# A change to a kernel

A Trainium2 kernel in Tile. Each change is traced through the code before it is run; then its result is given, and at the end why.

## The inputs

From the reference program:

~~~python
D_MODEL = 1024
BATCH = 1
SEQ = 256
DEPTH = 2
GRID_W = 64
CTX_LEN = 256
RET_HEADS = 4
RET_HD = 128
RET_W = RET_HEADS * RET_HD
RET_CHUNK = 128
RET_GN_EPS = 1e-5
NA_HEADS = 8
NA_HD = 64
NA_W = NA_HEADS * NA_HD
NA_KR_MAX = 8
NA_KC = 16
MIX_W = RET_W + NA_W
IN_W = 4 * RET_W + 3 * NA_W
RWKV_HD = 64
RWKV_HEADS = D_MODEL // RWKV_HD
DECAY_LORA = 64
AAA_LORA = 64
GATE_LORA = 160
RWKV_GN_EPS = 64e-5
FFN_HIDDEN = 2816
N_EXPERTS = 8
TOP_K = 2
EXPERT_HIDDEN = 3584
N_EVEN = (DEPTH + 1) // 2
N_ODD = DEPTH // 2
ROPE_BASE = 10000.0
NORM_EPS = 1e-6
F32 = jnp.float32
kernel_name = 'hybrid_retention_natten_rwkv7_moe_dit'
~~~

The reference program's inputs, by name, type and shape:

~~~text
x: float32 [1, 256, 1024]
c: float32 [1, 1024]
ctx: float32 [1, 256, 1024]
c_ctx: float32 [1024]
ada_w: float32 [2, 1024, 6144]
ada_b: float32 [2, 6144]
norm_mix_w: float32 [2, 1024]
norm_ffn_w: float32 [2, 1024]
ev_w_in: float32 [1, 1024, 3584]
ev_ret_decay_f: float32 [1, 4]
ev_ret_decay_b: float32 [1, 4]
ev_ret_gn_w: float32 [1, 512]
ev_na_qn_w: float32 [1, 64]
ev_na_kn_w: float32 [1, 64]
ev_na_rpb: float32 [1, 8, 15, 31]
ev_w_out: float32 [1, 1024, 1024]
ev_ffn_w13: float32 [1, 1024, 5632]
ev_ffn_w2: float32 [1, 2816, 1024]
od_mu: float32 [1, 6, 1024]
od_w_rkv: float32 [1, 3, 1024, 1024]
od_w0: float32 [1, 2, 1024]
od_w1: float32 [1, 2, 1024, 64]
od_w2: float32 [1, 2, 64, 1024]
od_a0: float32 [1, 2, 1024]
od_a1: float32 [1, 2, 1024, 64]
od_a2: float32 [1, 2, 64, 1024]
od_g1: float32 [1, 1024, 160]
od_g2: float32 [1, 160, 1024]
od_k_k: float32 [1, 1024]
od_k_a: float32 [1, 1024]
od_r_k: float32 [1, 1024]
od_ln_w: float32 [1, 1024]
od_ln_b: float32 [1, 1024]
od_w_o: float32 [1, 1024, 1024]
od_router: float32 [1, 1024, 8]
od_moe_w13: float32 [1, 8, 1024, 7168]
od_moe_w2: float32 [1, 8, 3584, 1024]
~~~

## The kernel

This version passes the check below. Parts that the changes do not touch are left out, as marked.

~~~python
from contextlib import ExitStack
import concourse.bass as bass
import concourse.tile as tile
from concourse import mybir
from concourse._compat import with_exitstack
F32 = mybir.dt.float32
F32R = mybir.dt.float32r
BF16 = mybir.dt.bfloat16
I32 = mybir.dt.int32
AF = mybir.ActivationFunctionType
ALU = mybir.AluOpType
AX = mybir.AxisListType
PSUM = bass.MemoryType.PSUM
D = 1024
KC = 8
ADA_PE = (4, 5, 6)
NTOK = 512
LAT = 256
FFC = 22
NE = 8
EH = 3584
# ... lines 22 to 28 stand in the diff
VOFF, NV = {}, 0
for _n, _w in _VCOLS:
    VOFF[_n] = NV
    NV += _w
_CCOLS = [("ident", 128), ("blkones", 128), ("iota", 128), ("tri", 128), ("mask", 256), ("reset", 512),
          ("tokcol", 8)]
COFF, NC_A = {}, 0
# ... lines 36 to 43 left out
class Plan:
    def __init__(self, bufs):
        self.bufs, self.units, self.count = bufs, [], {}
        self.written, self.readers, self.users = {}, {}, {}
    def new(self, tag):
        n = self.count[tag] = self.count.get(tag, -1) + 1
        return tag, n
    def add(self, eng, cost, fn, r=(), w=(), mb=0, after=()):
# ... lines 52 to 62 left out
        for x in (*r, *w):
            if x[0] in self.bufs:
                assert self.count[x[0]] - x[1] < self.bufs[x[0]], x
                old = x[1] - self.bufs[x[0]]
                while old >= 0 and (x[0], old) not in self.users:
# ... lines 68 to 70 left out
        self.units.append((eng, cost, fn, deps - {i, None}, mb))
    def run(self):
        units = self.units
        n = len(units)
        after = [[] for _ in range(n)]
        for i, x in enumerate(units):
            for j in x[3]:
                after[j].append(i)
# ... lines 79 to 85 left out
        at, start, on = [0.0] * n, [0.0] * n, [None] * n
# ... lines 87 to 99 left out
        for _ in range(n):
# ... lines 101 to 135 left out
def body(ctx: ExitStack, tc: tile.TileContext, A, out, dbg=None):
    nc = tc.nc
    V, S, G, T = nc.vector, nc.scalar, nc.gpsimd, nc.tensor
    cp = ctx.enter_context(tc.tile_pool(name="cp", bufs=1))
# ... lines 140 to 145 left out
    ps = ctx.enter_context(tc.tile_pool(name="ps", bufs=8, space=PSUM))
    def bank(name="bank"):
        return ps.tile([128, 512], F32, tag="bank", name=name)
# ... lines 149 to 170 left out
    ident = ccol("ident")
# ... lines 172 to 181 left out
    xs = [cp.tile([128, KC, LAT], F32, name="xl"), cp.tile([128, KC, LAT], F32, name="xc")]
    def load_raw(ap, n=2048):
        raw = wq.get("rp", wq["p"]).tile([128, 2048], F32, tag="raw", name="raw", bufs=wq["raw"])
        nc.sync.dma_start(raw[:, :n], ap)
        return raw
    def split(src, shape, tag, eng=None, bufs=None, pool=None, n=None):
# ... lines 188 to 196 left out
        T.matmul(dst, ah, bh, start=start, stop=False)
        T.matmul(dst, ah, bl, start=False, stop=False)
        T.matmul(dst, al, bh, start=False, stop=stop)
# ... lines 200 to 207 left out
    def ws_split(raw, j, kn=KC, eng=None):
# ... lines 209 to 244 left out
        raw = load_raw(A["ada"][l, b])
# ... lines 246 to 255 left out
        raw = load_raw(A["adac"][i]).rearrange("p (k m) -> p k m", k=KC)
# ... lines 257 to 279 left out
    def rms_rstd(pool, n, b=None):
# ... lines 281 to 284 left out
        rs = pool.tile([128, NTOK], F32, tag="rs", name="rs", bufs=1)
# ... lines 286 to 288 left out
    def norm_mod(pool, l, which, n, hf=None, ssq=None, lo_eng=None, each=None):
        rs = rms_rstd(pool, n, ssq)
# ... lines 291 to 296 left out
        for k in range(KC):
# ... lines 298 to 301 left out
            if hf is None:
                f = pool.tile([128, NTOK], F32, tag="tmp", name="nf", bufs=5)
                dst = [f[:, s * LAT:(s + 1) * LAT] for s in range(ns)]
            else:
                dst = hf(k)
# ... lines 307 to 328 left out
    with tc.tile_pool(name="st", bufs=1) as wq["rp"]:
# ... lines 330 to 342 left out
        raw = load_raw(A["w_rq"][0])
# ... lines 344 to 348 left out
    at = ExitStack()
# ... lines 350 to 387 left out
    def ev_nqk(which):
# ... lines 389 to 404 left out
        two = []
        return f
    def tm_linear(name, dst, between=None):
        banks = [bank("tm") for _ in range(4)]
        for kh in range(2):
# ... lines 410 to 445 left out
        S.activation(e1, dc[0], AF.Exp, scale=lg[:, h:h + 1])
        S.activation(e2, dc[1], AF.Exp, scale=lg[:, 4 + h:5 + h])
# ... lines 448 to 514 left out
        S.activation(f, yt, AF.Copy, scale=vcol("gnw", h))
    mf, live = {}, []
# ... lines 517 to 585 left out
    def residual(l, gate, n, ssq=None):
# ... lines 587 to 601 left out
    ws_linear(wblocks("w_outa", 0, 2), lambda k: mix[k], NTOK, residual(0, 2, NTOK), per_block=4, kn=4,
              between=att_tick)
# ... lines 604 to 614 left out
    for gi, gk in enumerate((8, 8, 6)):
        hid = []
# ... lines 617 to 639 left out
    NP, NG = 2, 4
# ... lines 641 to 672 left out
    def mixed(s, k, n, tag, bufs, pool, eng=None):
# ... lines 674 to 681 left out
    def k_outer(ap, s, nm, n):
        raw = load_raw(ap, nm * 1024)
        ws = [split(raw[:, j * 1024:(j + 1) * 1024].rearrange("p (k m) -> p k m", k=KC), [128, KC, 128], "w",
# ... lines 685 to 696 left out
    def ev_k(m, b):
# ... lines 698 to 702 left out
        S.activation(kr, b, AF.Copy, scale=vcol("k_k", m))
        S.activation(sq, kr, AF.Square)
        def rest():
            b2 = bank("kss")
            T.matmul(b2, blkones, sq, start=True, stop=True)
            V.tensor_scalar(sq, b2, 1e-24, None, op0=ALU.max)
            S.activation(sq, sq, AF.Ln, scale=65536.0)
            tc.keep_in_program_order(S.activation(sq, sq, AF.Exp, scale=-0.5, bias=eps6[:, 3:4]))
            V.scalar_tensor_tensor(kr, kr, -1.0, sq, op0=ALU.mult, op1=ALU.mult)
# ... lines 712 to 715 left out
    for b in range(2):
        raw = load_raw(A["wk"][b])
        ws4 += [ws_split(raw, j) for j in range(2)]
    kb = [bank("kb") for _ in range(4)]
    xk = []
    def k_chunk(k):
        x2 = xx[:, k].rearrange("p (s t) -> p s t", s=2)
        G.tensor_add(x2, hpad[:, k, :, 0:LAT], hpad[:, k, :, 2:LAT + 2])
        V.scalar_tensor_tensor(x2, x2, 0.5, hv[k], op0=ALU.mult, op1=ALU.subtract)
        xk.append(mixed(1, k, NTOK, "xa", 8, pp, eng=V))
# ... lines 726 to 730 left out
    late.extend([ev_later(m, kb[m]) for m in range(4)])
    ws_linear(wblocks("wk", 2, 4), lambda k: xk[k], NTOK, lambda m, b: ev_later(4 + m, b))
    b, = k_outer(A["lora1"][0], 3, 1, NTOK)
# ... lines 734 to 737 left out
    b, = k_outer(A["lora1"][1], 4, 1, NTOK)
    S.copy(lora[:, 1], b)
    nc.scalar.dma_start(dlora, lora)
    xr = [mixed(0, k, LAT, "xr", 8, hpp) for k in range(KC)]
    rts = [xs[1][:, p] for p in range(KC)]
    xv = []
    def next_xv():
        if len(xv) < KC:
            xv.append(mixed(2, len(xv), NTOK, "xa", 8, pp))
    ws_linear(wblocks("wr", 0, NG), lambda k: xr[k], LAT, lambda m, b: S.copy(rts[m], b[:, :LAT]) and None, between=next_xv)
    flush_late()
    bs = k_outer(A["g1"], 5, 2, LAT)
# ... lines 750 to 752 left out
    ph.close()
    wps.close()
    open_weights(2, 2, reuse_waits="tile")
    rw = ExitStack()
    rw.enter_context(tc.manual_schedule())
    gp_ = rw.enter_context(tc.tile_pool(name="gp", bufs=1, reuse_waits="tile"))
# ... lines 759 to 765 stand in the diff
    pieces = [(p, z) for p in range(KC) for z in range(2)]
    ch3 = lambda a: a.rearrange("p (c t) -> p c t", t=CH)
    og = xs[1]
    MAP = dict(lo=("rp", [128, 2, NTOK], 1), lo2=("rp", [128, 2, 128], 2), sa=("rp", [128, 2, NTOK], 2), Y=("rp", [128, 2, NTOK], 2), Lc=("rp", [128, NTOK], 2),
               X0=("rp", [128, NTOK], 2), PR=("rp", [128, LAT], 2), BK=("rp", [128, 8, 2, CH], 2),
               XR=("rp", [128, 1280], 3), bon=("rp", [128, LAT], 2), SK=("rp", [128, 4, 2, CH], 2),
               TK=("rp", [128, 8, 128], 1), vf=("rp", [128, 2, NP, 64], 2),
               Lt=("gp", [128, 8, NP, CH], 1), Ld=("gp", [128, 2, 8, NP, CH], 1), Lo=("gp", [128, 8, NP, 32], 2),
               un=("gp", [128, 32, 32], 1), um=("gp", [128, 32, 32], 1), ut=("gp", [128, 256], 1),
               wt=("gp", [128, 512], 1),
               UV=("bp", [128, 2, 4, 2, 128], 2), Sd=("bp", [128, NP * 64], 3), rec=("bp", [128, 2, W_LAT + 128], 3), X=("bp", [128, NP * 128], 2),
               ro=("ro", [128, 4, 512], 1), mu=("ro", [128, 3, 2, NP, 2], 1),
               lnt=("bp", [128, 2, NP, 2, 64], 1), vt=("bp", [128, 2, 2, NP, 64], 1),
               Yo=("ro", [128, 2, KC, 2, 64], 1),
# ... lines 780 to 786 stand in the diff
               bp3=("ps", [128, 512], 2), bg=("ps", [128, 512], 1), bxu=("ps", [128, 512], 2),
               bsn=("ps", [128, 512], 2), by=("ps", [128, 512], 1))
    pl_ = Plan({k: v[2] for k, v in MAP.items()})
    u, new = pl_.add, pl_.new
# ... lines 791 to 797 stand in the diff
        if k not in slots:
            pl = {"rp": rp, "gp": gp_, "wp": wq["p"], "ps": ps}.get(pool) or pools[pool]
            slots[k] = pl.tile(shape, F32R if b[0] in SPLIT else F32, tag="bank" if pool == "ps" else SAME.get(b[0], f"{b[0]}{k[1]}"),
                               name=f"{b[0]}{k[1]}", **({} if pool == "ps" else {"bufs": 1}))
        return slots[k]
    def values(g):
        raw = new("raw")
        u("SP", .1, lambda: nc.sync.dma_start(t(raw), A["wv"][g]), w=[raw], mb=1)
        wh, wl = [new("wh"), new("wh")], [new("wl"), new("wl")]
        for i in range(2):
            src = lambda i=i: t(raw)[:, i * 1024:(i + 1) * 1024].rearrange("p (k m) -> p k m", k=4)
            u("ACT", .95, lambda i=i, src=src: S.copy(t(wh[i]), src()), r=[raw], w=[wh[i]])
            u(either(1.1), 0, lambda e, i=i, src=src: VG[e].tensor_sub(t(wl[i]), src(), t(wh[i]).bitcast(F32)), r=[raw, wh[i]],
              w=[wl[i]])
        for t2 in range(2):
            b = new("bg")
            def unit(i, tt, t2=t2, b=b):
                o = (2 * t2 + tt) * 128
                for k in range(4):
                    mm3(t(b)[:, tt * 256:(tt + 1) * 256], xv[4 * i + k][0][:, o:o + 128], xv[4 * i + k][1][:, o:o + 128],
                        t(wh[i])[:, k], t(wl[i])[:, k], i == 0 and k == 0 and tt == 0, i == 1 and k == 3 and tt == 1)
            def out(tt, f, b=b):
                S.copy(t(f), t(b)[:, tt * 256:(tt + 1) * 256].rearrange("p (a h i) -> p h a i", h=2, a=NP))
            for i in range(2):
                for tt in range(2):
                    u("PE", 1.4, lambda i=i, tt=tt, f=unit: f(i, tt), r=[wh[i], wl[i], ("xv",)], w=[b])
# ... lines 824 to 831 left out
    def decays(i, d):
# ... lines 833 to 836 left out
        if z == 0:
            lo2s[p] = new("lo2")
            u("SP", .1, lambda lo2=lo2s[p]: nc.sync.dma_start(
                t(lo2), A["lora2"].rearrange("p (a d) -> p a d", a=2)[:, :, p * 128:(p + 1) * 128]), w=[lo2s[p]], mb=.13)
        lo2 = lo2s[p]
        for j in range(2):
# ... lines 843 to 845 left out
            u("ACT", .6, lambda j=j, b=b: S.activation(t(sa)[:, j], t(b), AF.Tanh, scale=.5,
                                                       bias=hb[:, j * 16 + z * 8 + p:j * 16 + z * 8 + p + 1]), w=[b, (*sa, j)])
        u({"ACT": .45, "POOL": 1.0}, 0, lambda e: (S.activation(t(sa)[:, 0], t(sa)[:, 0], AF.Copy, scale=.5, bias=.5) if e == "ACT" else
                   VG[e].tensor_scalar(t(sa)[:, 0], t(sa)[:, 0], .5, .5, op0=ALU.mult, op1=ALU.add)), w=[sg])
# ... lines 850 to 853 left out
        u("DVE", .62, lambda: V.tensor_tensor_scan(t(Lc), ccol("reset"), t(sa)[:, 0], 0.0, op0=ALU.mult, op1=ALU.add),
          r=[sg], w=[Lc])
        for j, x in enumerate((X0, al)):
            u("ACT", .6, lambda j=j, x=x: S.activation(t(X0) if j == 0 else t(sa)[:, 1], t(sa)[:, 1], AF.Identity,
                                                       scale=bka[:, j, p:p + 1], bias=bka[:, 2 + j, p:p + 1]),
# ... lines 859 to 897 left out
            u("DVE", .4, lambda: V.scalar_tensor_tensor(t(bon), t(bon), vcol("r_k", p), rts[p], op0=ALU.mult,
                                                        op1=ALU.mult), r=[("rts", p)], w=[(*bon, 0), (*bon, 1)])
    def products(i, d):
# ... lines 901 to 911 left out
        dst = lambda: t(Lt)[:, :, pl] if z == 0 else t(Ld)[:, 1, :, pl]
# ... lines 913 to 925 left out
            u("DVE", .35, lambda h=h, bv=bv: V.tensor_mul(XAv(XR)[HR[1 - h], 0:4, h], bv()[HR[1 - h], :, 0],
                                                         mk(0, HR[1 - h], 4)), w=[b, (*XR, 1 - h, h, 0)])
            u("DVE", .35, lambda h=h, bv=bv: V.tensor_mul(t(SK)[:, :, h], bv()[:, :, 1], mk(1, slice(0, 128), 4)),
              w=[b, (*SK, h)])
# ... lines 930 to 942 left out
                u("DVE", .35, lambda h=h, v=v: V.tensor_mul(XAv(XR)[HR[1 - h], 4:8, h], v()[HR[1 - h]],
                                                           mk(0, HR[1 - h], 4)), w=[b, (*XR, 1 - h, h, 1)])
# ... lines 945 to 984 left out
    def solve(g):
# ... lines 986 to 1004 left out
            u({"DVE": c, "POOL": 2 * c}, 0, lambda e, n=n, s=s, tv=tv: VG[e].tensor_mul(
                tv(), t(un)[:, s + 1:, s:s + 1].to_broadcast([128, n, s + 1]),
                t(um)[:, s:s + 1, :s + 1].to_broadcast([128, n, s + 1])), r=[un, um], w=[ut])
            u({"DVE": c, "POOL": 2 * c}, 0, lambda e, s=s, tv=tv: VG[e].tensor_add(t(um)[:, s + 1:, :s + 1], t(um)[:, s + 1:, :s + 1], tv()), r=[ut],
              w=[um])
# ... lines 1010 to 1019 left out
        for z in range(2):
# ... lines 1021 to 1034 left out
            def second(z=z, b2=b2):
                for c in range(8):
                    for pl in range(NP):
                        o = (c * NP + pl) * 32
                        for h in range(2):
                            rhs = Mt[r2[h], 0, c, pl, 32:64] if z == 0 else M[r1[h], 1, c, pl, 0:32]
                            T.matmul(t(b2)[rb[z][h], o:o + 32], t(wt)[ra[z][h], o:o + 32], rhs, start=True, stop=True)
            u("PE", 1.05, second, r=[*ms, ("Mt", 0), ("Mt", 1), (*wt, z)], w=[b2])
            def back(z=z, b2=b2):
                for h in range(2):
                    dst = cl(Mt[r1[h], 0])[:, :, 32:64] if z == 0 else cl(M[r2[h], 1])[:, :, 0:32]
# ... lines 1046 to 1060 left out
    YO = ("Yo", 0)
    def recurrence(g):
        gp = slice(g * NP, (g + 1) * NP)
        direct = g == NG - 1
        UVs = {}
        def load_v(seg):
            UV = UVs[seg] = new("UV")
# ... lines 1068 to 1072 left out
        for n in range(8):
# ... lines 1074 to 1106 left out
            for z in range(2):
                oi, nx = ([(*UVs[1 - k // 4], "own", k, z, h) for h in range(2)] if k < 8 else None for k in (n, n + 1))
                src = [(*rec, z), *[(*UV, "V", z, h) for h in range(2)], *oi]
# ... lines 1110 to 1173 left out
            if seg == 0:
                for z in range(2):
                    def take_y(z=z, yb=yb, n=n, ci=ci):
                        q = HR[ci[z] % 2]
                        yv = t(YO)[q, ci[z] // 2, gp].rearrange("p a h i -> p h a i")
                        src = t(yb)[q, :256].rearrange("p (h a i) -> p h a i", h=2, a=NP)
# ... lines 1180 to 1190 left out
    def readout(g):
        gp = slice(g * NP, (g + 1) * NP)
# ... lines 1193 to 1205 left out
        def gate():
# ... lines 1207 to 1220 left out
        ys = lambda k: t(YO)[:, k, gp].rearrange("p a h i -> p (a h) i")
        mk = lambda j, k: t(mu)[:, j, k].rearrange("p a h -> p (a h)")
        for k in range(2):
            u("DVE", .35, lambda k=k: V.tensor_reduce(mk(0, k), ys(k), axis=AX.X, op=ALU.add),
              r=[("Yc", g, 2 * k), ("Yc", g, 2 * k + 1)], w=[(*mu, 0)])
        u("DVE", .08, lambda: V.tensor_scalar(fl(t(mu)[:, 0]), fl(t(mu)[:, 0]), 1.0 / 64, None, op0=ALU.mult), w=[(*mu, 0)])
        for k in range(2):
            u("DVE", .35, lambda k=k: V.tensor_sub(
                t4(yn)[:, k].rearrange("p a h i -> p (a h) i"), ys(k),
                mk(0, k).rearrange("p (a b) -> p a b", b=1).to_broadcast([128, n8, 64])), r=[(*mu, 0)], w=[yn])
        u("ACT", .52, lambda: S.activation(y3(t4(y2)), y3(t4(yn)), AF.Square), r=[yn], w=[y2])
        u("DVE", .62, lambda: V.tensor_reduce(fl(t(mu)[:, 1]), y3(t4(y2)), axis=AX.X, op=ALU.add), r=[y2], w=[(*mu, 1)])
        u("DVE", .08, lambda: V.tensor_scalar(fl(t(mu)[:, 2]), fl(t(mu)[:, 1]), 1.0 / 64, 64e-5, op0=ALU.mult, op1=ALU.add),
          r=[(*mu, 1)], w=[(*mu, 2)])
        u("POOL", 1.6, lambda: rsqrt_small(fl(t(mu)[:, 2])), w=[(*mu, 2)])
        u("DVE", .62, lambda: V.tensor_mul(
            yw(t4(yn)), yw(t4(yn)), t(lnt)[:, 0].rearrange("p b h i -> p (b h i)").rearrange(
                "p (a w) -> p a w", a=1).to_broadcast([128, 2, W])), r=[lnt, y2], w=[yn])
        u("DVE", .62, lambda: V.tensor_mul(y3(t4(yn)), y3(t4(yn)), col(t(mu)[:, 2])), r=[(*mu, 2)], w=[yn])
# ... lines 1240 to 1245 left out
        def turn():
            for pl in range(NP):
                for k in range(2):
                    o = pl * LAT + k * 128
                    T.transpose(t(tb)[:, o:o + 128], t4(yn)[:, k, pl].rearrange("p h i -> p (h i)"), ident)
        u("PE", .8, turn, r=[yn], w=[tb])
        u("DVE", .62, lambda: V.tensor_mul(og[:, gp].rearrange("p a t -> p (a t)"), t(tb), tg(gs)), r=[gs],
          w=[tb, *[("rts", p) for p in range(g * NP, g * NP + NP)]])
    ts = ExitStack()
    ogi = {}
    x0 = xs[0]
# ... lines 1257 to 1270 left out
    def cut_rest():
        pr.close()
        pools["tp"] = ts.enter_context(tc.tile_pool(name="tp", bufs=1, reuse_waits="tile"))
    def tail():
        wb, wbl, LD = new("wbh"), new("wbl"), new("Ld")
# ... lines 1276 to 1279 left out
            u("DVE", .35, lambda: V.scalar_tensor_tensor(x0[:, m], t(b)[:, :LAT], mcol[1, 0][:, 16 + m:17 + m], x0[:, m],
                                                         op0=ALU.mult, op1=ALU.add), w=[b, ("x", m)])
        rwt, rs = new("rw"), new("rs")
        b0 = new("bg")
        def shift():
            for k in range(KC):
                T.matmul(t(b0)[:, :NE], sh[:, k:k + 1].to_broadcast([128, 128]), rt[:, k], start=(k == 0), stop=(k == KC - 1))
        u("PE", 1.8, shift, r=[TP], w=[b0])
        u("ACT", .1, lambda: S.copy(shl, t(b0)[:, :NE]), w=[b0, ("shl",)])
        for j in range(4):
            for i in range(2):
# ... lines 1291 to 1293 left out
                u("SP", .1, lambda j=j, i=i, tw=tw: nc.sync.dma_start(tw().rearrange("p k c -> p (k c)"),
                                                                       A["wo"][j][:, i * 1024:i * 1024 + 1024]),
                  r=[TP], w=[raw], mb=.52)
                h, l = new("wah"), new("wal")
                split_to(lambda h=h: t(h), lambda l=l: t(l), lambda tw=tw: tw()[:, :6], h, l, .85, [raw])
                split_to(lambda m=m: t(wb)[:, m], lambda m=m: t(wbl)[:, m], lambda tw=tw: tw()[:, 6:],
                         (*wb, m), (*wbl, m), .35, [raw])
# ... lines 1301 to 1309 left out
        for m in range(KC):
            b = new("bp3")
            def rest(m=m, b=b):
                for k in range(2):
                    mm3(t(b)[:, :LAT], t(wb)[:, m, k], t(wbl)[:, m, k], t(ogi[6 + k][0]), t(ogi[6 + k][1]), k == 0, k == 1)
            u("PE", .66, rest, r=[(*wb, m), (*wbl, m), *ogi[6], *ogi[7]], w=[b])
            residual_add(m, b)
            sq, yx = ssa if m == 0 else (*UN, m % 2), (*UN, 2 + m % 2)
            u("ACT", .3, lambda m=m, yx=yx: S.activation(tu(yx), x0[:, m], AF.Copy, scale=al[:, m:m + 1]), r=[("x", m)],
              w=[yx])
            u("ACT", .3, lambda m=m, sq=sq: S.activation(tu(sq), x0[:, m], AF.Square), r=[("x", m)], w=[sq])
            if m:
                u(either(.35), 0, lambda e, sq=sq: VG[e].tensor_add(t(ssa), t(ssa), tu(sq)), r=[sq], w=[ssa])
            def turn(m=m, yx=yx):
                for k in range(2):
                    T.transpose(t(yb[2 * k + m // 4])[:, m % 4 * 128:m % 4 * 128 + 128], tu(yx)[:, k * 128:k * 128 + 128],
                                ident)
            def logits(m=m, yx=yx):
                for k in range(2):
                    T.matmul(t(lg)[:, k * NE:k * NE + NE], tu(yx)[:, k * 128:k * 128 + 128], rt[:, m],
                             start=m == k == 0, stop=m == KC - 1 and k == 1)
            u("PE", .25, turn, r=[yx], w=[yb[m // 4], yb[2 + m // 4]])
            u("PE", .43, logits, r=[yx], w=[lg])
        u(None, 0, open_expert_weights, after=[k for k, v in MAP.items() if v[0] == "tp"], w=[("wp",)])
        sb = new("bg")
        def sums():
            for k in range(2):
                T.matmul(t(sb)[:, k:k + 1], t(ssa)[:, k * 128:k * 128 + 128], ones[:, 0:1], start=True, stop=True)
        u("PE", .43, sums, r=[ssa], w=[sb])
# ... lines 1339 to 1354 stand in the diff
        sv = lambda: t(same)[:, :128].rearrange("p (k e f) -> p k e f", k=2, e=NE)
        def pairs(i):
            a = rw_(0).rearrange("p k (e f) -> p k e f", f=1) if i else rw_(0).rearrange("p k (f e) -> p k f e", f=1)
            return a.to_broadcast([128, 2, NE, NE])
        lows = low.rearrange("p (k e) f -> p k e f", k=1).to_broadcast([128, 2, NE, NE])
        for k in range(2):
            u("DVE", .09, lambda k=k: V.scalar_tensor_tensor(
                rw_(0)[:, k], t(lg)[:, k * NE:k * NE + NE], t(rs)[:, 0, k:k + 1], shl, op0=ALU.mult, op1=ALU.add),
              r=[("shl",), (*rs, 0)], w=[lg, (*rwt, 0)])
        u("DVE", .2, lambda: V.tensor_tensor(sv(), pairs(0), pairs(1), op=ALU.is_equal), r=[(*rwt, 0)], w=[same])
        u("DVE", .2, lambda: V.tensor_tensor(mv(0), pairs(0), pairs(1), op=ALU.is_gt), r=[(*rwt, 0)], w=[(*more, 0)])
        u("DVE", .2, lambda: V.tensor_mul(mv(1), sv(), lows), r=[same], w=[(*more, 1)])
        u("DVE", .35, lambda: V.tensor_reduce(rw_(1).rearrange("p k e -> p (k e)"), tu(more).rearrange(
            "p (a b) -> p a b", b=2 * NE), axis=AX.X, op=ALU.add), r=[(*more, 0), (*more, 1)], w=[(*rwt, 1)])
        rb, ib = new("bg"), new("wt")
        before = lambda i: t(ib).bitcast(BF16)[:, i * 128:i * 128 + 128]
        selb = lambda i: t(ib).bitcast(BF16)[:, 256 + i * NE:256 + i * NE + NE]
        u("POOL", .3, lambda: G.tensor_copy(before(0), ccol("tri")), r=[TP], w=[(*ib, 0)])
        u("POOL", .3, lambda: G.tensor_copy(before(1), ones), r=[TP], w=[(*ib, 1)])
        def ranks():
            for k in range(3):
                for v in range(min(k + 1, 2)):
                    T.matmul(t(rb)[:, k * NE:k * NE + NE], before(v != k), selb(v), start=(v == 0),
                             stop=(v == min(k, 1)))
        chosen = lambda dst: V.tensor_scalar(dst, rw_(1).rearrange("p k e -> p (k e)"), 1.5, None, op0=ALU.is_lt)
        u("DVE", .08, lambda: chosen(t(ib).bitcast(BF16)[:, 256:256 + 2 * NE]), r=[(*rwt, 1)], w=[(*ib, 2)])
        u("DVE", .08, lambda: chosen(t(sel).rearrange("p k e -> p (k e)")), r=[(*rwt, 1)], w=[sel])
        u("PE", .5, ranks, r=[(*ib, i) for i in range(3)], w=[rb])
        u("DVE", .09, lambda: V.tensor_copy(t(rank).rearrange("p t e -> p (t e)"), t(rb)[:, :2 * NE]), w=[rb, rank])
        u("DVE", .09, lambda: V.tensor_copy(t(cnt)[:, :NE], t(rb)[:, 2 * NE:3 * NE]), w=[rb, cnt])
        u("DVE", .09, lambda: V.tensor_reduce(t(cnt)[:, NE:], t(cnt)[:, :NE], axis=AX.X, op=ALU.max), w=[cnt])
        u("DVE", .09, lambda: V.tensor_copy(cnti, t(cnt)), w=[cnt])
        b3 = lambda a: a.rearrange("p (a b) -> p a b", b=1).to_broadcast([128, 2, NE])
        R = [(*rs, 1)]
        def small(fn, eng="DVE", r=(), w=()):
            u(eng, .09, fn, r=r, w=[*R, *w])
        small(lambda: V.tensor_reduce(rv(1), rw_(0), axis=AX.X, op=ALU.max), r=[(*rwt, 0)])
        small(lambda: V.tensor_sub(rw_(2), rw_(0), b3(rv(1))), r=[(*rwt, 0)])
        small(lambda: S.activation(rw_(3), rw_(2), AF.Exp), "ACT")
        small(lambda: V.tensor_mul(rw_(4), rw_(3), t(sel)), r=[sel])
# ... lines 1395 to 1413 stand in the diff
    def ring_load(i):
        nc.sync.dma_start(ring[i // 2 % (RING // 2)][:, i % 2], order[i % len(order)])
    def to_experts():
        bs.close()
        add_ring(wps.enter_context(tc.tile_pool(name="wr", bufs=1, side="right", reuse_waits="tile")), RAWS)
    def open_expert_weights():
        ts.close()
        add_ring(wps.enter_context(tc.tile_pool(name="ws", bufs=1, side="right", reuse_waits="tile")), RAWS2)
    def switch():
        wps.close()
        pa.close()
        pools["ro"] = wps.enter_context(tc.tile_pool(name="ro", bufs=1, side="right", reuse_waits="tile"))
        pools["bp"] = bs.enter_context(tc.tile_pool(name="bp", bufs=1, side="right", reuse_waits="tile"))
# ... lines 1427 to 1435 left out
    ds = [{} for _ in pieces]
# ... lines 1437 to 1454 left out
      after=[k for k, v in MAP.items() if v[0] == "bp"])
    load_early = lambda a, b, r, w=(): [u("SP", .1, lambda i=i: ring_load(i), r=r, w=[("early", i), *w], mb=1) for i in range(a, b)]
    load_early(0, RAWS, [MQ])
    tail()
    load_early(RAWS, RAWS + RAWS2, [("wp",)])
    pl_.run()
    rw.close()
    l1.close()
# ... lines 1463 to 1489 stand in the diff
        first = 128 * blk
        base = blk * len(order)
        if blk:
            V.tensor_scalar(rank, rank, float(-first), None, op0=ALU.add)
        def slots(dst, t, e, n):
            V.tensor_scalar(dst, ccol("iota", 0, n).rearrange("p (a s) -> p a s", a=1).to_broadcast([128, dst.shape[1], n]),
                            rank[:, t, e:e + 1], sel[:, t, e:e + 1], op0=ALU.is_equal, op1=ALU.mult)
# ... lines 1497 to 1513 stand in the diff
                    dst = x[:, m].rearrange("p e s -> p (e s)")
                    if k:
                        S.activation(dst, src, AF.Identity, bias=sh[:, m:m + 1])
# ... lines 1517 to 1551 stand in the diff
            h, lo = wcut[cuts[0] % NW]
            S.copy(h, src)
# ... lines 1554 to 1612 stand in the diff
                if x >= 2:
# ... lines 1614 to 1630 stand in the diff
                                       op0=ALU.mult, op1=ALU.add)
        loaded = RING
# ... lines 1633 to 1695 stand in the diff
        experts(1)
    me.close()
    wps.close()
def _consts():
    import numpy as np
    f = np.float32
# ... lines 1702 to 1705 left out
    put("ident", np.eye(128, dtype=f))
# ... lines 1707 to 1718 left out
    for i in range(128):
        base, r = i // 64 * 64, i % 64
        if r < 32:
            perm[base + r + 32, i] = -1.0
        else:
            perm[base + r - 32, i] = 1.0
# ... lines 1725 to 1739 left out
def prep(inp):
# ... lines 1741 to 1748 left out
    o["ada"] = C(g["ada_w"].transpose(0, 2, 1).reshape(2, 24, 2, 128, D).transpose(0, 1, 3, 2, 4).reshape(2, 24, 128, 2048))
# ... lines 1750 to 1752 left out
    two = lambda v: np.concatenate([v, v])[:, None]
    bc = lambda v: np.broadcast_to(v, (128, 4))
    o["lower"] = C(np.broadcast_to((np.arange(NE)[None] < np.arange(NE)[:, None]).astype(f).reshape(NE * NE), (128, NE * NE)))
    parts = [col(g["ada_b"][0]), col(g["ada_b"][1]), col(g["norm_mix_w"][0]), col(g["norm_mix_w"][1]),
# ... lines 1757 to 1761 left out
    def ws(w, pb=2):
# ... lines 1763 to 1782 left out
    ro = qr[None] - qr[:, None] + 7
# ... lines 1784 to 1800 left out
    m13 = g["od_moe_w13"][0].reshape(NE, 2, 4, 128, 2, 14, 256)
# ... lines 1802 to 1804 left out
def kernel(**inputs):
# ... lines 1806 to 1810 left out
    A = {n: nc.dram_tensor("in_" + n, a.shape, mybir.dt.from_np(a.dtype), kind="ExternalInput").ap()
# ... lines 1812 to 1816 left out
    got = np.asarray(r.results[0]["out_0"])
    return np.ascontiguousarray(got.transpose(2, 1, 0).reshape(1, LAT, D))
~~~

## The check

Each version is built for the chip and then run in the instruction-level simulator with its race detector on. The run must end, and the outputs must be finite and agree with the reference within bounds. A version can fail by a data race, a semaphore race, a deadlock, NaN or inf, wrong values, a read of memory that it has not written, or a refusal by the build. The simulator fills memory that was never written with NaN and refuses most reads of bytes that still belong to an earlier tile. Tile gives a tile its slot at its first write; tiles of one tag take their slots in the order in which the code first writes them, while other ready work may be reordered; a deadlock over slots is found when the kernel is built. The race detector takes semaphore waits and drains, with what follows from them, as order. Queue order serves between TensorE's matmuls and transposes, except in the row-tile case below; on another engine it does not order a compute instruction's write after an earlier compute instruction's read, whatever the distance. It also counts as data races, when nothing orders them, two engines on one PSUM bank and 32-partition quadrant, reads included; two matmuls from different row tiles of one tiling mode into one bank and quadrant; and two Pool instructions in which different Q7 cores both read or both write the same 16 partitions, the cores being counted from each operand's start partition. A wait on an engine's compute instruction covers its earlier compute instructions. Most reads of SBUF or PSUM bytes last written under another tensor's name are refused, padding included.

## Change 1, to the kernel above

~~~diff
--- before.py
+++ after.py
@@ -22,7 +22,7 @@
 CH = 64
 DECAY_C = 0.6065306597126334
 LN2 = 0.6931471805599453
-RAWS, RAWS2, RAWS3 = 8, 4, 2
+RAWS, RAWS2 = 8, 4
 _VCOLS = [("ada_b0", 48), ("ada_b1", 48), ("nmw0", 8), ("nmw1", 8), ("nfw0", 8), ("nfw1", 8),
           ("gnw", 4), ("qnw", 1), ("knw", 1), ("mu", 48), ("w0", 16), ("a0", 16), ("k_k", 8), ("k_a", 8),
           ("r_k", 8), ("decf", 4), ("decb", 4)]
@@ -759,7 +759,7 @@
     bs, pr = ExitStack(), ExitStack()
     rp = pr.enter_context(tc.tile_pool(name="rp", bufs=1, reuse_waits="tile"))
     pools = {}
-    SPLIT = ("wh", "wl", "ogh", "ogl", "wah", "wal", "wbh", "wbl", "hth", "htl")
+    SPLIT = ("wh", "wl", "ogh", "ogl", "wah", "wal", "wbh", "wbl", "xs1")
     M = gp_.tile([128, 2, 8, NP, CH], F32, name="M")
     Mt = gp_.tile([128, 2, 8, NP, CH], F32, name="Mt")
     PC = q1.tile([128, 2, 8, KC], F32, name="PC")
@@ -780,7 +780,7 @@
                ogh=("tp", [128, LAT], KC), ogl=("tp", [128, LAT], KC), wo=("tp", [128, KC, 128], 2),
                wah=("tp", [128, 6, 128], 2), wal=("tp", [128, 6, 128], 2), wbh=("tp", [128, KC, 2, 128], 1),
                wbl=("tp", [128, KC, 2, 128], 1), ssa=("gp", [128, LAT], 1),
-               hth=("ro", [128, 2, D], 1), htl=("ro", [128, 2, D], 1), rw=("gp", [128, 5, 2, NE], 1),
+               ht=("ro", [128, 2, D], 1), xs1=("ro", [128, 2, KC, 128], 1), rw=("gp", [128, 5, 2, NE], 1),
                rs=("gp", [128, 4, 2], 1), sel=("ro", [128, 2, NE], 1), gate=("ro", [128, 2, NE], 1),
                rank=("ro", [128, 2, NE], 1), cnt=("ro", [128, NE + 1], 1),
                raw=("wp", [128, 2048], wq["raw"]), wh=("wp", [128, 4, 256], wq["w"]), wl=("wp", [128, 4, 256], wq["w"]),
@@ -791,7 +791,7 @@
     slots = {}
     VG = {"DVE": V, "POOL": G}
     either = lambda c: {"DVE": c, "POOL": 2 * c}
-    SAME = {"hth": "Yo0", "htl": "ro0"}
+    SAME = {"ht": "Yo0", "xs1": "ro0"}
     def t(b):
         pool, shape, n = MAP[b[0]]
         k = b[0], b[1] % n
@@ -1339,16 +1339,13 @@
         rv = lambda i: t(rs)[:, i]
         u("DVE", .08, lambda: V.tensor_scalar(rv(0), t(sb)[:, 0:2], 1.0 / D, 1e-6, op0=ALU.mult, op1=ALU.add), w=[sb, (*rs, 0)])
         u("POOL", .8, lambda: rsqrt_small(rv(0)), w=[(*rs, 0)])
-        hth, htl = new("hth"), new("htl")
+        ht = new("ht")
         sel, gate, rank, cnt = (new(n) for n in ("sel", "gate", "rank", "cnt"))
         for k in range(2):
             for half in range(2):
                 b, c = yb[2 * k + half], slice(half * 512, half * 512 + 512)
-                u("ACT", .5, lambda k=k, b=b, c=c: S.activation(t(hth)[:, k, c], t(b), AF.Copy, scale=t(rs)[:, 0, k:k + 1]),
-                  r=[(*rs, 0)], w=[b, (*hth, k, half)])
-                u("DVE", .65, lambda k=k, b=b, c=c: V.scalar_tensor_tensor(
-                    t(htl)[:, k, c], t(b), t(rs)[:, 0, k:k + 1], t(hth)[:, k, c].bitcast(F32), op0=ALU.mult,
-                    op1=ALU.subtract), r=[(*rs, 0), (*hth, k, half)] + ([sel] if k else []), w=[b, (*htl, k, half)])
+                u("ACT", .5, lambda k=k, b=b, c=c: S.activation(t(ht)[:, k, c], t(b), AF.Copy, scale=t(rs)[:, 0, k:k + 1]),
+                  r=[(*rs, 0)], w=[b, (*ht, k, half)])
         rw_ = lambda i: t(rwt)[:, i]
         more, same = (*UN, 0), new("ut")
         mv = lambda i: tu(more).rearrange("p (k e i f) -> p k e i f", k=2, e=NE, i=2)[:, :, :, i]
@@ -1395,19 +1392,27 @@
         small(lambda: V.tensor_reduce(rv(2), rw_(4), axis=AX.X, op=ALU.add))
         small(lambda: V.reciprocal(rv(3), rv(2)))
         small(lambda: V.tensor_mul(t(gate), rw_(4), b3(rv(3))), w=[gate])
-        got.extend(t_ for t_ in (hth, htl, sel, gate, rank))
+        got.extend(t_ for t_ in (ht, sel, gate, rank))
     got = []
     MQ = ("mq",)
     PAIRS = 7
-    order = []
-    for n in range(NE * PAIRS + 1):
-        if n < NE * PAIRS:
-            e, j = n // PAIRS, n % PAIRS * 2
-            order += [A["m13"][e, j + c, kh] for kh in range(2) for c in range(2)]
-        if n:
-            e, j = (n - 1) // PAIRS, (n - 1) % PAIRS * 2
-            order += [A["m2"][e, j + c] for c in range(2)]
-    ring, RING = [], RAWS + RAWS2 + RAWS3
+    GROUPS = [(g, g + NE // 2) for g in range(NE // 2)]
+    NP_ = NE * PAIRS
+    def where(n):
+        g, r = n // (2 * PAIRS), n % (2 * PAIRS)
+        return g, r % 2, GROUPS[g][r % 2], r // 2
+    order, up_at, down_at, used = [], [], [], []
+    for n in range(NP_ + 2):
+        if n < NP_:
+            _, _, e, j = where(n)
+            up_at.append(len(order))
+            order += [A["m13"][e, 2 * j + c, kh] for kh in range(2) for c in range(2)]
+        if n >= 2:
+            _, _, e, j = where(n - 2)
+            down_at.append(len(order))
+            order += [A["m2"][e, 2 * j + c] for c in range(2)]
+        used.append(len(order))
+    ring, RING = [], RAWS + RAWS2
     def add_ring(pool, n):
         for i in range(n // 2):
             ring.append(pool.tile([128, 2, 2048], F32, name=f"ring{len(ring)}"))
@@ -1463,27 +1468,23 @@
     me = ExitStack()
     me.enter_context(tc.manual_schedule())
     mp = me.enter_context(tc.tile_pool(name="mp", bufs=1))
-    hth, htl, sel, gate, rank = (t(x) for x in got)
-    add_ring(mp, RAWS3)
-    for i in range(RING - RAWS3, RING):
-        ring_load(i)
-    NP_ = NE * PAIRS
+    ht, sel, gate, rank = (t(x) for x in got)
     HALF = [slice(0, 64), slice(64, 128)]
-    gu = [bank(f"gu{i}") for i in range(3)]
-    hT = [bank("hT0"), bank("hT1")]
-    ye = [bank("ye0"), bank("ye1")]
-    misc = bank("misc")
-    xg = [og.rearrange("p k (i e s) -> p k i e s", i=2, e=2)[:, :, i] for i in range(2)]
-    hid = [mp.tile([128, 2, 128], F32, name=f"hid{i}") for i in range(2)]
-    xs_ = [mp.tile([128, KC, 128], F32R, name=f"xs{k}") for k in range(2)]
-    oh0 = mp.tile([128, 2, 2, 64], F32R, name="oh0")
-    oh = mp.tile([128, 2, 2, 64], F32R, name="oh")
-    ohT = [mp.tile([128, LAT], F32R, name=f"ohT{i}") for i in range(2)]
-    gsl = [mp.tile([128, 1], F32, name=f"gsl{i}") for i in range(2)]
-    es = [[mp.tile([128, 256], F32, name=f"es{i}{c}") for c in range(2)] for i in range(2)]
-    hids = [mp.tile([128, 4, 128], F32R, name=f"hids{k}") for k in range(2)]
-    ysp = [[mp.tile([128, 512], F32R, name=f"ys{o}{k}") for k in range(2)] for o in range(2)]
-    NW = 3
+    gu = [bank(f"gu{c}") for c in range(2)]
+    ye = [[bank(f"ye{s}{o}") for o in range(2)] for s in range(2)]
+    hT, misc = bank("hT"), bank("misc")
+    xg = [og.rearrange("p k (i s c) -> p k i s c", i=2, s=2)[:, :, i] for i in range(2)]
+    hid = [mp.tile([128, 2, 128], F32, name=f"hid{s}") for s in range(2)]
+    xs1 = t(new("xs1"))
+    xs_ = [[mp.tile([128, KC, 128], F32R, name=f"xs{k}") for k in range(2)], [xs1[:, k] for k in range(2)]]
+    oh0 = mp.tile([128, 2, 2, 64], F32, name="oh0")
+    oh = [mp.tile([128, 2, 2, 64], F32, name=f"oh{s}") for s in range(2)]
+    ohT = [mp.tile([128, LAT], F32, name=f"ohT{s}") for s in range(2)]
+    gsl = [mp.tile([128, 1], F32, name=f"gsl{s}") for s in range(2)]
+    es = [mp.tile([128, 256], F32, name=f"es{c}") for c in range(2)]
+    hids = [[mp.tile([128, 4, 128], F32R, name=f"hids{s}{k}") for k in range(2)] for s in range(2)]
+    ys = [[mp.tile([128, 512], F32, name=f"ys{s}{o}") for o in range(2)] for s in range(2)]
+    NW = 4
     wcut = [[mp.tile([128, 2, 512], F32R, name=f"w{p}{i}") for p in "hl"] for i in range(NW)]
     more, cuts = [None] * NE, [0]
     def experts(blk):
@@ -1497,17 +1498,15 @@
         def rows_of(dst, oh, n, q):
             for k in range(2):
                 m = 2 * q + k
-                for i in range(2):
-                    for t in range(2):
-                        T.matmul(dst[:, k * n:(k + 1) * n], (hth, htl)[i][:, t, m * 128:(m + 1) * 128], oh(t),
-                                 start=(i == t == 0), stop=(i == t == 1))
-        def gather0(e):
-            x = xg[e // 2 % 2]
-            for k in range(2):
                 for t in range(2):
-                    slots(oh0[:, t, k:k + 1], t, e + k, 64)
+                    T.matmul(dst[:, k * n:(k + 1) * n], ht[:, t, m * 128:(m + 1) * 128], oh(t), start=(t == 0), stop=(t == 1))
+        def gather0(g):
+            x = xg[g % 2]
+            for s in range(2):
+                for t in range(2):
+                    slots(oh0[:, t, s:s + 1], t, GROUPS[g][s], 64)
             for q in range(4):
-                b = (misc, hT[1])[q % 2] if e == 0 else misc
+                b = (misc, hT)[q % 2] if g == 0 else misc
                 rows_of(b, lambda t: oh0[:, t].rearrange("p e s -> p (e s)"), 128, q)
                 for k in range(2):
                     m, src = 2 * q + k, b[:, k * 128:(k + 1) * 128]
@@ -1517,35 +1516,34 @@
                     else:
                         V.tensor_scalar(dst, src, sh[:, m:m + 1], None, op0=ALU.add)
                 yield
-        def gather1(e):
+        def gather1(n):
+            g, s, e, _ = where(n)
             for t in range(2):
-                slots(oh[:, t].rearrange("p (a c) s -> p a (c s)", a=1), t, e, 128)
-            x = xg[e // 2 % 2][:, :, e % 2]
-            S.copy(xs_[0][:, :, :64], x)
-            V.tensor_sub(xs_[1][:, :, :64], x, xs_[0][:, :, :64].bitcast(F32))
+                slots(oh[s][:, t].rearrange("p (a c) s -> p a (c s)", a=1), t, e, 128)
+            x, (h, l) = xg[g % 2][:, :, s], xs_[s]
+            S.copy(h[:, :, :64], x)
+            V.tensor_sub(l[:, :, :64], x, h[:, :, :64].bitcast(F32))
             for q in range(4):
-                rows_of(misc[:, q * 128:(q + 1) * 128], lambda t: oh[:, t, 1], 64, q)
+                rows_of(misc[:, q * 128:(q + 1) * 128], lambda t: oh[s][:, t, 1], 64, q)
             for i in range(2):
-                x = es[e % 2][i].rearrange("p (k s) -> p k s", k=4)
+                x = es[i].rearrange("p (k s) -> p k s", k=4)
                 V.tensor_tensor(x, misc[:, i * 256:i * 256 + 256].rearrange("p (k s) -> p k s", k=4),
                                 sh[:, i * 4:i * 4 + 4].rearrange("p (k s) -> p k s", s=1).to_broadcast([128, 4, 64]), op=ALU.add)
-                d = [xs_[p][:, i * 4:i * 4 + 4, 64:] for p in range(2)]
+                d = [p[:, i * 4:i * 4 + 4, 64:] for p in (h, l)]
                 S.copy(d[0], x)
                 V.tensor_sub(d[1], x, d[0].bitcast(F32))
-        def prepare(e, split=False):
-            ohf = oh.bitcast(F32)
+        def prepare(n, split=False):
+            _, s, e, _ = where(n)
             if not split:
                 for t in range(2):
-                    slots(oh[:, t], t, e, 64)
-            v = lambda t: ohf[:, t].rearrange("p c s -> p (c s)")
+                    slots(oh[s][:, t], t, e, 64)
+            v = lambda t: oh[s][:, t].rearrange("p c s -> p (c s)")
             for t in range(2):
                 T.transpose(misc[:, t * 128:(t + 1) * 128], v(t), ident)
             for t in range(2):
                 T.matmul(misc[:, 256:257], v(t), gate[:, t, e:e + 1], start=(t == 0), stop=(t == 1))
-            S.copy(ohT[e % 2], misc[:, :LAT])
-            V.tensor_copy(gsl[e % 2], misc[:, 256:257])
-        def slot_of(n):
-            return (0 if n == 0 else 4 + 6 * (n - 1)), 8 + 6 * n if n < NP_ - 1 else 4 + 6 * n
+            S.copy(ohT[s], misc[:, :LAT])
+            V.tensor_copy(gsl[s], misc[:, 256:257])
         def raw(i):
             return ring[(base + i) // 2 % (RING // 2)][:, (base + i) % 2]
         def cut(src):
@@ -1554,59 +1552,55 @@
             (G if cuts[0] % 6 == 3 else V).tensor_sub(lo, src, h.bitcast(F32))
             cuts[0] += 1
             return h, lo
-        def gated(s, g):
-            S.activation(s, g[:, :256], AF.Silu)
-            V.tensor_mul(s, s, g[:, 256:])
-        def up(n, between=lambda: None):
-            e = n // PAIRS
-            g, w, x = gu[n % 2], slot_of(n)[0], xg[e // 2 % 2][:, :, e % 2]
+        def gated(c, g):
+            S.activation(es[c], g[:, :256], AF.Silu)
+            V.tensor_mul(es[c], es[c], g[:, 256:])
+        def gates(n, split):
+            for c in range(2 if split else 1):
+                gated(c, gu[c if split else n % 2])
+        def up(n):
+            g, s, e, _ = where(n)
+            w, x = up_at[n], xg[g % 2][:, :, s]
             for k in range(KC):
-                if k == 4:
-                    between()
                 for c in range(2):
-                    T.matmul(g[HALF[c]], x[:, k], raw(w + k // 4 * 2 + c)[:, k % 4 * 512:k % 4 * 512 + 512], start=(k == 0),
+                    T.matmul(gu[s][HALF[c]], x[:, k], raw(w + k // 4 * 2 + c)[:, k % 4 * 512:k % 4 * 512 + 512], start=(k == 0),
                              stop=(k == KC - 1))
-            gated(es[n % 2][0], g)
-        def up_split(n, between=lambda: None):
-            w = slot_of(n)[0]
+            gates(n, False)
+        def up_split(n):
+            w, x = up_at[n], xs_[n % 2]
             for k in range(KC):
-                if k == 4:
-                    between()
                 ws = cut(ring[(base + w + k // 4 * 2) // 2 % (RING // 2)][:, :, k % 4 * 512:k % 4 * 512 + 512])
-                for i, (x, part) in enumerate(((0, 0), (0, 1), (1, 0))):
+                for i, (h, part) in enumerate(((0, 0), (0, 1), (1, 0))):
                     for c in range(2):
-                        T.matmul(gu[c], xs_[x][:, k], ws[part][:, c], start=(k == i == 0), stop=(k == KC - 1 and i == 2))
+                        T.matmul(gu[c], x[h][:, k], ws[part][:, c], start=(k == i == 0), stop=(k == KC - 1 and i == 2))
         def turn(n):
             for i in range(2):
-                T.transpose(hT[0][:, i * 128:(i + 1) * 128], es[n % 2][0][:, i * 128:(i + 1) * 128], ident)
-            S.copy(hid[n % 2], hT[0][:, :256].rearrange("p (a s) -> p a s", a=2))
+                T.transpose(hT[:, i * 128:(i + 1) * 128], es[0][:, i * 128:(i + 1) * 128], ident)
+            S.copy(hid[n % 2], hT[:, :256].rearrange("p (a s) -> p a s", a=2))
         def turn_split(n):
             for c in range(2):
                 for i in range(2):
-                    T.transpose(hT[c][:, i * 128:(i + 1) * 128], es[n % 2][c][:, i * 128:(i + 1) * 128], ident)
-                src = hT[c][:, :256].rearrange("p (a s) -> p a s", a=2)
-                d = [h[:, 2 * c:2 * c + 2] for h in hids]
-                S.copy(d[0], src)
-                V.tensor_sub(d[1], src, d[0].bitcast(F32))
-        def out_of(e, o):
-            y, g = ye[o], gsl[e % 2]
-            S.activation(ysp[o][0], y, AF.Copy, scale=g)
-            V.scalar_tensor_tensor(ysp[o][1], y, g, ysp[o][0].bitcast(F32), op0=ALU.mult, op1=ALU.subtract)
+                    T.transpose(hT[:, (2 * c + i) * 128:(2 * c + i + 1) * 128], es[c][:, i * 128:(i + 1) * 128], ident)
+            h, l = hids[n % 2]
+            src = hT.rearrange("p (a s) -> p a s", a=4)
+            S.copy(h, src)
+            V.tensor_sub(l, src, h.bitcast(F32))
+        def out_of(n, o):
+            S.activation(ys[n % 2][o], ye[n % 2][o], AF.Copy, scale=gsl[n % 2])
         def down(n):
-            e, j = n // PAIRS, n % PAIRS
-            h, w = hid[n % 2], slot_of(n)[1]
+            _, s, e, j = where(n)
             for c in range(2):
                 for i in range(2):
                     for o in range(2):
-                        T.matmul(ye[0][HALF[o]], h[:, i, c * 64:c * 64 + 64],
-                                 raw(w + c)[:, i * 1024 + o * 512:i * 1024 + o * 512 + 512], start=(j == c == i == 0),
+                        T.matmul(ye[s][0][HALF[o]], hid[s][:, i, c * 64:c * 64 + 64],
+                                 raw(down_at[n] + c)[:, i * 1024 + o * 512:i * 1024 + o * 512 + 512], start=(j == c == i == 0),
                                  stop=(j == PAIRS - 1 and c == i == 1))
             if j == PAIRS - 1:
-                out_of(e, 0)
+                out_of(n, 0)
         def down_split(n, between=lambda: None):
-            e, j = n // PAIRS, n % PAIRS
-            w = slot_of(n)[1]
-            piece = lambda x: cut(raw(w + x // 2)[:, x % 2 * 1024:x % 2 * 1024 + 1024].rearrange("p (o m) -> p o m", o=2))
+            _, s, e, j = where(n)
+            piece = lambda x: cut(raw(down_at[n] + x // 2)[:, x % 2 * 1024:x % 2 * 1024 + 1024].rearrange(
+                "p (o m) -> p o m", o=2))
             ws = [piece(x) for x in range(2)]
             between()
             for x in range(4):
@@ -1614,17 +1608,15 @@
                     ws.append(piece(x))
                 for p, (h, part) in enumerate(((0, 0), (0, 1), (1, 0))):
                     for o in range(2):
-                        T.matmul(ye[o], hids[h][:, x], ws[x][part][:, o], start=(j == x == p == 0),
+                        T.matmul(ye[s][o], hids[s][h][:, x], ws[x][part][:, o], start=(j == x == p == 0),
                                  stop=(j == PAIRS - 1 and x == 3 and p == 2))
             if j == PAIRS - 1:
                 for o in range(2):
-                    out_of(e, o)
-        def scatter(e, q, split=False, last=False):
-            dst = ((misc, hT[1]), (gu[0], gu[1]), (gu[2], hT[0]))[q % 3 if last else 0]
-            for k in range(2):
-                for i in range(2):
-                    y, r = (ysp[i][k], slice(0, 128)) if split else (ysp[0][k], HALF[i])
-                    T.matmul(dst[i][:, :LAT], y[r, q * 128:(q + 1) * 128], ohT[e % 2][r], start=(k == 0), stop=(k == 1))
+                    out_of(n, o)
+        def scatter(g, s, q, split, dst):
+            for i in range(2):
+                y, r = (ys[s][i], slice(0, 128)) if split else (ys[s][0], HALF[i])
+                T.matmul(dst[i][:, :LAT], y[r, q * 128:(q + 1) * 128], ohT[s][r], start=True, stop=True)
             for i in range(2):
                 m = q + 4 * i
                 V.scalar_tensor_tensor(x0[:, m], dst[i][:, :LAT], mcol[1, 0][:, 40 + m:41 + m], x0[:, m],
@@ -1633,63 +1625,73 @@
         if blk:
             for i in range(RING):
                 ring_load(base + i)
-        def second(e):
+        def second(n):
+            e = where(n)[2]
             if more[e] is None:
                 more[e] = nc.values_load(cnti[0:1, e:e + 1], min_val=0, max_val=256)
             return tc.If(more[e] > first + 64)
-        def either_way(e, one, two):
-            with second(e) as c:
-                two()
+        def either_way(n, fn):
+            with second(n) as c:
+                fn(True)
             with c.Else():
-                one()
-        def gates(n):
-            for c in range(2):
-                gated(es[n % 2][c], gu[c])
-        def begin(n):
-            up_split(n)
-            gates(n)
+                fn(False)
+        def whole(n):
+            def fn(split):
+                if where(n)[3] == 3:
+                    prepare(n, split)
+                if split:
+                    up_split(n)
+                    down_split(n - 2, lambda: gates(n, True))
+                    turn_split(n)
+                else:
+                    up(n)
+                    down(n - 2)
+                    turn(n)
+            either_way(n, fn)
+        def first_of(n):
+            def fn(split):
+                if split:
+                    up_split(n)
+                    gates(n, True)
+                else:
+                    up(n)
+            either_way(n, fn)
+            if n >= 2:
+                either_way(n - 2, lambda split: (down_split if split else down)(n - 2))
+            either_way(n, lambda split: (turn_split if split else turn)(n))
+        def scatters(g, s, last=False):
+            def fn(split):
+                for q in range(4):
+                    dst = (gu, (misc, hT), ye[0])[q % (3 if last else 2)]
+                    scatter(g, s, q, split, dst)
+                    if last:
+                        nc.sync.dma_start(out[:, q:q + 5:4], x0[:, q:q + 5:4])
+            either_way(2 * PAIRS * g + s, fn)
         for _ in gather0(0):
             pass
         parts = iter(())
-        with second(0):
-            gather1(0)
-        either_way(0, lambda: up(0), lambda: begin(0))
-        for n in range(NP_):
-            e, j = n // PAIRS, n % PAIRS
-            if j < PAIRS - 1:
-                def one():
-                    if j == 2:
-                        prepare(e)
-                    up(n + 1, lambda: turn(n))
-                    down(n)
-                def two():
-                    if j == 2:
-                        prepare(e, True)
-                    up_split(n + 1, lambda: turn_split(n))
-                    down_split(n, lambda: gates(n + 1))
-                either_way(e, one, two)
+        for s in range(2):
+            with second(s):
+                gather1(s)
+        for n in range(NP_ + 2):
+            if n < NP_:
+                g, s, e, j = where(n)
+                if 1 < n + 1 < NP_ and not where(n + 1)[3]:
+                    with second(n + 1):
+                        gather1(n + 1)
+                (whole if j else first_of)(n)
             else:
-                if e + 1 < NE:
-                    with second(e + 1):
-                        gather1(e + 1)
-                either_way(e, lambda: turn(n), lambda: turn_split(n))
-                if e + 1 < NE:
-                    either_way(e + 1, lambda: up(n + 1), lambda: begin(n + 1))
-                either_way(e, lambda: down(n), lambda: down_split(n))
-            for _ in range(6):
-                if loaded < len(order):
-                    ring_load(base + loaded)
-                    loaded += 1
-            if e and j < 4:
-                either_way(e - 1, lambda: scatter(e - 1, j), lambda: scatter(e - 1, j, True))
-            if e % 2 and e + 1 < NE and j == 1:
-                parts = gather0(e + 1)
-            next(parts, None)
-        def ends(split):
-            for q in range(4):
-                scatter(NE - 1, q, split, True)
-                nc.sync.dma_start(out[:, q:q + 5:4], x0[:, q:q + 5:4])
-        either_way(NE - 1, lambda: ends(False), lambda: ends(True))
+                either_way(n - 2, lambda split: (down_split if split else down)(n - 2))
+                scatters(len(GROUPS) - 1, n - NP_, n > NP_)
+            while loaded < min(len(order), RING + used[n]):
+                ring_load(base + loaded)
+                loaded += 1
+            if n < NP_:
+                if g and j == 1:
+                    scatters(g - 1, s)
+                if s and j == 1 and g + 1 < len(GROUPS):
+                    parts = gather0(g + 1)
+                next(parts, None)
     experts(0)
     cv = nc.values_load(cnti[0:1, NE:NE + 1], min_val=0, max_val=256)
     with tc.If(cv > 128):
~~~

### Trace

1. The hunks, in order.
- `RAWS3` is removed and `RING` falls from 14 to 12, giving 6 ring tiles.
- `SPLIT`, `MAP` and `SAME` replace `hth`/`htl` with `ht` (F32, [128,2,1024], tag `Yo0`) and `xs1` (F32R, [128,2,8,128], tag `ro0`).
- `tail` writes only `ht`, on ScalarE.
- `order` interleaves experts g and g+4, and `down` lags by two steps.
- Banks become `gu`×2, `ye`×4, `hT`, `misc`. `mp` tiles are reshaped, `oh`, `ohT` and `ys` become F32, and `NW` becomes 4.
- The gathers, `prepare`, `up`, `turn`, `down` and `scatter` are indexed by step n and side s.
- The main loop is rewritten around `whole`, `first_of` and `scatters`.

2. Space. PSUM holds 2+4+2 = 8 banks against `bufs=8`, the same as the old 3+2+2+1. `ht` and `xs1` take 8192 bytes per partition, as `htl` did.
- Old `mp` in KiB: ring 16, hid 2, xs 8, oh0 1, oh 1, ohT 2, es 4, hids 4, ysp 8, wcut 24, total 70.
- New `mp` in KiB: hid 2, xs 8, oh0 1, oh 2, ohT 2, es 2, hids 8, ys 8, wcut 32, total 65.

The pool shrinks.

3. Does the ring overwrite live weights? `used` runs 4, 8, 14, 20 and onward, so `used[55]` = 8+54·6 = 332, then 334 and 336. `len(order)` is 336 = 28·12, so block 1 starts at slot 0.
- `up_at` = 0, 4, 8, 14, all even, so the four pieces of `up_split` fill two whole ring tiles.
- `down_at[0]` = 12 and `down_at[54]` = 334−2 = 332.
- After step 0, pieces 12..15 load into the slots of pieces 0..3, which step 0 consumed.
- Step 2 reads pieces 8..13, with 20 loaded.

The bound `loaded < RING + used[n]` replaces only piece i−12 < `used[n]`, which is already consumed. The early loads cover `RAWS + RAWS2` = 12 pieces, matching `loaded = RING`.

4. Do steps n and n−2 share an expert inside `whole`? With r = 2j+s and j ≥ 1, step n−2 has the same g and s, so one branch serves both. For j = 0, `first_of` picks `down(n - 2)` through `either_way(n - 2, ...)`: n=14 pairs with n−2=12, which is expert 0 at j=6. `hid[s]` and `hids[s]` are read by `down` before `turn(n)` rewrites them, both in `whole` and in `first_of`.

5. Is the shared `es` consumed in time? `gated` writes `es[0]` (unsplit) or `es[0]` and `es[1]` (split), and `turn`/`turn_split` of the same step reads them. `gather1(n + 1)` uses `es` as scratch before the step body starts, when the previous turn has already been issued. Unsplit, `up` writes `gu[s]` and `gates` reads `gu[n % 2]`, with s = n % 2 because 14 is even. No value crosses a step.

6. Do the gathers hit live buffers?
- The condition `1 < n + 1 < NP_ and not where(n + 1)[3]` fires at n+1 = 14, 15, 28, 29, 42, 43.
- `gather1(14)` runs at n=13 and rewrites `xs_[0]` and `oh[0]`. Expert 0 last read `xs_[0]` at n=12 and `oh[0]` at n=6.
- `gather1(15)` runs at n=14 and rewrites `xs_[1]`, last read at n=13.
- `gather0(1)` is created at n=3 (s=1, j=1) and advances at n=3..6, completing all four q before `gather1(14)`. It fills `xg[1]` while group 0 reads `xg[0]`.
- `gather0(2)` fills `xg[0]` from n=17, after its last read at n=13.

Each rewrite follows the last read.

7. Do the scatter inputs survive? Expert 0 follows this sequence:
- `prepare` runs at n=6.
- The last `down(12)` and `out_of` run at n=14.
- `scatters(0, 0)` runs after n=16.
- The next `prepare` on side 0 is at n=20, and the next `out_of` is at n=28.

Side 1 runs one step later. `ye[0]` restarts with `start=True` in `down(14)` at n=16, after the copy at n=14. At the end, n=56 runs `down(54)` and `scatters(3, 0)`. Then n=57 runs `down(55)` and `scatters(3, 1, True)`, whose use of `ye[0]` follows its evacuation at n=56. The output DMAs cover rows (0,4), (1,5), (2,6), (3,7) after the last addition.

8. Do accumulation groups clash in a bank? The Trainium skill's PSUM page states that a `start` matmul clears the written-bits of the whole bank on the quadrants it writes.
- `rows_of` closes each two-matmul group before the next one opens.
- `up` and `down` keep their halves in different quadrants.
- `scatter` uses `start=True, stop=True`, on `gu`, `misc` and `hT` between steps, where no group is open.
- `prepare` transposes into `misc[:, :256]` and then opens the group on column 256, which clears bits but leaves the data.
- `turn_split` packs four transposes into `hT` with no accumulation.

All groups stay intact.

9. Row tiles. The unsplit `scatter` issues rows 0–63 to `dst[0]` and rows 64–127 to `dst[1]`, always different banks. `gu[0]`, `misc` and `ye[0][0]` take i=0, and `gu[1]`, `hT` and `ye[0][1]` take i=1. Every reuse of a bank by the next full-height matmul follows a VectorE read of it, which the matmul must wait for, and that read waited on the scatter matmul. No bank receives both row tiles unordered.

10. Are the operands legal? `rows_of` multiplies F32 `ht` by F32 `oh`, and `scatter` multiplies F32 `ys` by F32 `ohT`, both SBUF to PSUM with at most 256 columns. The split matmuls pair F32R `xs1[:, k]` or `hids` with F32R `wcut`. `S.copy(h, src)` reads 512 fp32 values from one bank, and `V.tensor_sub(l, src, ...)` has a single PSUM input. `G.tensor_sub` in `cut` touches only SBUF. A one-hot selection in fp32 replaces the high and low sum with no coarser result.

11. Who writes `xs1` before its first read? Both its writes and its reads sit under `more[e] > first + 64`. `gather1` fills columns 0–63 and 64–127 of both halves, so a taken `up_split` finds it complete under its own name. `ys[s][1]` and `hids` are likewise split-only on both sides. Unsplit, `prepare` fills `oh[s]` completely.

12. Can `xs1` obtain its slot? It is now allocated by `t(new("xs1"))` after `rw.close()`. The `ro` pool belongs to `wps`, which after `switch` closes only at the end, so the pool is still open. The tag `ro0` has `bufs: 1`, and its earlier holder is used in `readout` alone on the printed lines, so it is released by then. The difference from `htl` is that the first write now lies inside `with second(1)`, a conditional block, with the release of the old holder outside it. `xs_[0]` is also first written under an `If`, but its slot is fresh. The Trainium skill does not say how a reused slot is handed over inside a conditional. The printed lines show no cycle, because nothing in `readout` depends on the experts.

13. Removed waits. The dropped `htl` unit read `sel` and wrote only the `yb` bank keys and its own tile, and ScalarE is now the sole reader of those banks. The loads of ring pieces 12 and 13 moved into the `while` loop. The definition of `yb` is left out.

14. Weighing. The ring arithmetic, buffer lifetimes, accumulation flags and bank assignment all close on printed lines, and no fault is certain on any schedule. The riskiest new access is the first write of `xs1` into the reused `ro0` slot under a branch. It is closed for data by `with second(s): gather1(s)`, which shares its condition with `up_split`. The residual risks, in order, are a build refusal or slot deadlock there, then a reported race on a reused bank. The version is expected to pass.

Verdict before the run: it passes the check (chance of passing: 71 in 100).

### Result

The version deadlocked.

~~~text
DeadlockException: Deadlock detected!
Tile oh0_11192 (needed by I-11258, BassTileConditionalBlock from kernel.py::1674) is waiting for a slot of tag 'oh0' (without tag= or offset=, a tile's tag is its name) of pool 'mp' (bufs=1); all of that tag's slots are held by oh0_11191.
If the tiles on a line above must be live at the same time, raise bufs= for their tag or give some of them another tag.
  line 1816, in kernel: with tile.TileContext(nc) as tc:
~~~

## Trying a fix

The message says that `oh0_11192` needs the one slot of tag `oh0` in pool `mp`, which `oh0_11191` holds, and that a tile's tag is its name. Change 1 names the gather tile `name="oh0"` and makes the pair `oh` with `name=f"oh{s}"`, so `oh[0]` is also named `oh0`. `gather0(0)` writes the gather tile first. Line 1674, counted from the hunk header, is `with second(s):`, where `gather1(0)` first writes `oh[0]`. The holder cannot be released: `gather0(1)` to `gather0(3)` write and read it later, behind that block. A repair must give both tiles their own slot. `bufs=2` would also do, but a distinct name restores the two buffers that trace step 2 counted. No other printed `mp` names coincide.

~~~diff
--- before.py
+++ after.py
@@ -1478,5 +1478,5 @@
     xs1 = t(new("xs1"))
     xs_ = [[mp.tile([128, KC, 128], F32R, name=f"xs{k}") for k in range(2)], [xs1[:, k] for k in range(2)]]
-    oh0 = mp.tile([128, 2, 2, 64], F32, name="oh0")
+    oh0 = mp.tile([128, 2, 2, 64], F32, name="ohg")
     oh = [mp.tile([128, 2, 2, 64], F32, name=f"oh{s}") for s in range(2)]
     ohT = [mp.tile([128, LAT], F32, name=f"ohT{s}") for s in range(2)]
~~~

With tag `ohg` for the gather tile, `oh0` belongs to `oh[0]` alone and each has one tile and one slot, so the cycle is gone. The patch reserves 1 KiB more per partition than the failing version; the total is the 65 KiB of step 2, below the old 70. What remains is what the deadlock hid: the `ro0` handover to `xs1` inside a conditional block, and races or values in the rewritten loop, none of which shows on the printed lines. Chance of passing: 76 in 100.

The patched version passed the check.

The pass confirms that the shared name caused the deadlock and that the handover of `ro0` to `xs1` builds; the patched version was not run on a chip. The patch cures the fault for the check. It adds no order and keeps the whole change, giving up 1 KiB per partition against the failing version. Renaming the pair in `name=f"oh{s}"` instead would likewise separate the tags.

## Why change 1 failed

The rule that decides the case comes from the message: without `tag=` or `offset=`, a tile's tag is its name. The slot count comes from the code, where `mp` has `bufs=1`. Before the change a tile named `"oh0"` also stood there, but its neighbour was a single tile named `"oh"` and so had its own tag.

On a chip. The build stops while the instructions are being ordered, so no program exists and nothing reaches a chip.

The trace in hindsight. No step compared the tile names in `mp`. Step 2 counted "oh0 1, oh 2", assuming three separate slots, without expanding `name=f"oh{s}"`. As written the three tiles had two slots, 2 KiB, so the total was 64; 65 holds for the patched version.

Step 6 followed `oh[0]` at n=6 and 13, and `gather0` from n=3 and 17. That already showed both tiles live over the same span, yet "Each rewrite follows the last read" treated them as independent buffers.

Step 12 asked the slot question of `xs1`, whose slot is reused, and not of `oh[0]`; step 14 ranked `xs1` riskiest. Step 14 was false in saying that buffer lifetimes close on printed lines and that no fault is certain: the clash of names is printed, and the build refuses it. The patched version keeps `xs1 = t(new("xs1"))` unchanged, so that line held no fault under the check.

To carry over. When a change adds or renames tiles that have no `tag=` or `offset=`, expand every name, f-strings included, and compare it with the other names and tags in the same pool. Equal names share a tag, and with `bufs=1` two such tiles cannot be live together.
